# A change to a kernel

A Trainium2 kernel in raw Bass. Each change is traced through the code before it is run; then its result is given, and at the end why.

## The inputs

From the reference program:

~~~python
D_MODEL = 1024
BATCH = 1
SEQ = 256
DEPTH = 2
CTX_LEN = 256
GRID_W = 64
MLA_HEADS = 8
QK_NOPE_DIM = 64
QK_ROPE_DIM = 32
QK_HEAD_DIM = QK_NOPE_DIM + QK_ROPE_DIM
V_HEAD_DIM = 64
Q_LORA_RANK = 256
KV_LORA_RANK = 128
MLA_OUT = MLA_HEADS * V_HEAD_DIM
CONV_DIM = 512
CONV_K = 3
IN_SPLITS = [Q_LORA_RANK,
             Q_LORA_RANK + KV_LORA_RANK,
             Q_LORA_RANK + KV_LORA_RANK + QK_ROPE_DIM,
             Q_LORA_RANK + KV_LORA_RANK + QK_ROPE_DIM + CONV_DIM,
             Q_LORA_RANK + KV_LORA_RANK + QK_ROPE_DIM + 2 * CONV_DIM]
D_IN = Q_LORA_RANK + KV_LORA_RANK + QK_ROPE_DIM + 3 * CONV_DIM
KV_COL_START = Q_LORA_RANK
KV_COL_END = Q_LORA_RANK + KV_LORA_RANK + QK_ROPE_DIM
MIX_WIDTH = MLA_OUT + CONV_DIM
D_FF = 2816
N_MOD = 9
ROPE_BASE = 10000.0
EPS = 1e-6
Q_BLOCK = 128
ATTN_SCALE = 1.0 / math.sqrt(QK_HEAD_DIM)
HEAD_DIM = 64
ROPE_THETA = 10000.0
NEG_INF = -1e30
NA_HEADS = 8
NA_WIN_H = 8
NA_WIN_W = 16
DIFF_HEADS = 4
SWA_BLOCK = 128
def setup_inputs(seed=0):
    out = dict(first_inputs(seed))
    for name, value in second_inputs(seed + 1).items():
        if name != "x":
            out[name + "_2"] = value
    return out
def setup_inputs(seed=0):
    import zlib
    import numpy as np
    out = dict(_drawn_inputs(seed))
    spreads = {}
    factors = {'ctx': 3.274,
     'b_ada': 2.979,
     'q_norm_w': 8.0,
     'kv_norm_w': 8.0,
     'norm1_g_2': 5.319,
     'norm2_g_2': 4.097,
     'na_rpb_2': 8.0,
     'diff_lambda_2': 4.436,
     'diff_subln_g_2': 4.998,
     'swa_sink_2': 8.0}
    for name, (base, spread) in spreads.items():
        noise = np.random.default_rng([zlib.crc32(name.encode()), seed]).standard_normal(out[name].shape)
        drawn = base * np.exp(spread * noise) if base else spread * noise
        out[name] = __import__('jax').numpy.asarray(drawn.astype(out[name].dtype))
    for name, factor in factors.items():
        out[name] = (out[name] * factor).astype(out[name].dtype)
    return out
~~~

## The kernel

This version passes the check below. Parts that the changes do not touch are left out, as marked.

~~~python
from contextlib import ExitStack
from functools import lru_cache
import concourse.bass as bass
import numpy as np
from concourse import mybir
F32 = mybir.dt.float32
F32R = mybir.dt.float32r
U32 = mybir.dt.uint32
ALU = mybir.AluOpType
ACT = mybir.ActivationFunctionType
AX = mybir.AxisListType.X
P = 128
D = 1024
KC = D // P
# ... lines 15 to 19 left out
FC = FF // P
# ... lines 21 to 41 left out
PH, NKEYS, TOPK = 8, 128, 16
# ... lines 43 to 46 left out
SLOTS = 8
UNIT = 2048
# ... lines 49 to 64 left out
    at, out = 0, {}
# ... lines 66 to 137 left out
    before = [k for k in range(q) if row_buffer(k) == row_buffer(q)]
# ... lines 139 to 141 left out
    before = row_before(q)[0]
# ... lines 143 to 237 left out
        self.eng, self.sem, self.n = eng, sem, 0
# ... lines 239 to 252 left out
def build(nc, d, out_dram, stop=None):
    plan = Plan()
    lay, n_params = param_layout()
    with ExitStack() as ctx:
        sb = lambda name, shape: ctx.enter_context(nc.sbuf_tensor(name, shape, F32))
        sem = lambda name: ctx.enter_context(nc.semaphore(name))
# ... lines 259 to 261 left out
        def high_low(name, shape, at, floats=0):
            return nc.alloc_sbuf_tensor_at(name, shape, F32R, offset=at + 4 * floats)
        ring, ring_at = placed("weight_ring", [P, SLOTS, UNIT])
# ... lines 265 to 292 left out
            def take(*shape):
                n = int(np.prod(shape))
                v = work[:, at[0]:at[0] + n]
                at[0] += n
                assert at[0] <= WORK, at[0]
                if len(shape) > 1:
                    names = "abcd"[:len(shape)]
                    v = v.rearrange(f"p ({' '.join(names)}) -> p {' '.join(names)}", **dict(zip(names, shape)))
                return v
            return take
        ident, iota = param("ident"), param("iota")
        neg_lam, lam_tmp, sub_gain = small[:, 0:1], small[:, 1:8], small[:, 8:9]
        cond_rows = param("bias")[:, 0:2 * D].rearrange("p (b k) -> p b k", b=2)
        mod_product = param("bias")[:, 2 * D:3 * D]
        square_sum, norm_scale, table_out = small[:, 56:60], small[:, 60:64], small[:, 15:16]
        row_max, neg_max, row_sum, row_inv, sink_exp = (small[:, 16 + 8 * i:24 + 8 * i] for i in range(5))
        ones_ready, lam_sums, lam_exps = sem("ones_ready"), sem("lam_sums"), sem("lam_exps")
        params_loaded, x_loaded, ctx2_loaded = sem("params_loaded"), sem("x_loaded"), sem("ctx2_loaded")
        tables_loaded, gains_ready = sem("tables_loaded"), sem("gains_ready")
        squares_made, squares_added = sem("squares_made"), sem("squares_added")
        slot_full = [sem(f"slot_full{s}") for s in range(SLOTS)]
        panel_done = sem("panel_done")
        passed = {e: sem(f"{e}_passed") for e in ("pe", "act", "dve", "pool")}
        dve_step, pool_step = sem("dve_step"), sem("pool_step")
        cond_ready, rows_copied, rows_turned, mods_ready = sem("cond_ready"), sem("rows_copied"), sem("rows_turned"), sem("mods_ready")
        cond_rows_loaded, bias_loaded, mod_units_read = sem("cond_rows_loaded"), sem("bias_loaded"), sem("mod_units_read")
        products_made = sem("products_made")
        h_turned, rows_half, rows_made, index_ready = sem("h_turned"), sem("rows_half"), sem("rows_made"), sem("index_ready")
        rows_gathered = [sem(f"rows_gathered{b}") for b in range(2 * ROW_BUFFERS + 1)]
        picked_done, picked_gelu, picked_turned = sem("picked_done"), sem("picked_gelu"), sem("picked_turned")
        rows_summed, first_rows, second_rows = sem("rows_summed"), sem("first_rows"), sem("second_rows")
        sums_turned = sem("sums_turned")
        squares_ready, root_ready, scaled_ready = sem("squares_ready"), sem("root_ready"), sem("scaled_ready")
        x_added, summed, inverse_ready, table_ready = sem("x_added"), sem("summed"), sem("inverse_ready"), sem("table_ready")
        normed = sem("normed")
        h_rounded, h_split = sem("h_rounded"), sem("h_split")
        up_rounded, up_split, up_split_dve = sem("up_rounded"), sem("up_split"), sem("up_split_dve")
        down_rounded, down_split, down_split_dve = sem("down_rounded"), sem("down_split"), sem("down_split_dve")
        hidden_made, hidden_rounded, hidden_ready = sem("hidden_made"), sem("hidden_rounded"), sem("hidden_ready")
        values_half = sem("values_half")
        parts_rounded, parts_split = sem("parts_rounded"), sem("parts_split")
# ... lines 334 to 340 stand in the diff
        lora_ready, conv_input, conv_ready = sem("lora_ready"), sem("conv_input"), sem("conv_ready")
        scores_done, max_ready, exp_done = sem("scores_done"), sem("max_ready"), sem("exp_done")
        probs_turned, turned_copied = sem("probs_turned"), sem("turned_copied")
        outs_done, rows_ready = sem("outs_done"), sem("rows_ready")
        inverses_ready, pairs_scaled = sem("inverses_ready"), sem("pairs_scaled")
        sub_squared, sub_rooted, sub_scaled = sem("sub_squared"), sem("sub_rooted"), sem("sub_scaled")
        keys_scored, picks_ready = sem("keys_scored"), sem("picks_ready")
        softmax_in, softmax_out, routed_copied = sem("softmax_in"), sem("softmax_out"), sem("routed_copied")
        marks_ready, marks_weighted = sem("marks_ready"), sem("marks_weighted")
        gates_done, gates_copied = sem("gates_done"), sem("gates_copied")
        gates_stored = [sem(f"gates_stored{b}") for b in range(2)]
        gates_loaded = [sem(f"gates_loaded{b}") for b in range(2)]
        gelu_ready = sem("gelu_ready")
        gelu_stored = [sem(f"gelu_stored{b}") for b in range(2)]
        gelu_loaded = [sem(f"gelu_loaded{b}") for b in range(4)]
        result_ready, out_stored = sem("result_ready"), sem("out_stored")
        stages = []
        stages.append(("mods", "mods", dict(rounds=EARLY)))
        for l in range(2):
            m1 = lambda v, l=l: mod1[:, l, v * KC:(v + 1) * KC, :]
            last = TL if l == 1 else T
            stages.append(("norm", f"norm1_{l}", dict(t=T, gain=gain1[:, l, 0], shift=m1(0))))
            stages.append(("ffn", f"ffn1_{l}", dict(t=T, n=1, l=l, gate=gate1[:, l, 0])))
            stages.append(("norm", f"norm2_{l}", dict(t=T, gain=gain1[:, l, 1], shift=m1(3))))
            stages.append(("mix", f"mix_{l}", dict(t=last, l=l, gate=gate1[:, l, 1])))
            stages.append(("norm", f"norm3_{l}", dict(t=last, gain=gain1[:, l, 2], shift=m1(6))))
            stages.append(("ffn", f"ffn2_{l}", dict(t=last, n=2, l=l, gate=gate1[:, l, 2])))
        stages.append(("final", "final1", dict(gain=param("final1"))))
        for l, name in ((0, "even"), (1, "odd")):
            m2 = lambda v, l=l: mod2[:, l, v * KC:(v + 1) * KC, :]
            last = TL if l == 1 else T
            stages.append(("norm", f"{name}_norm", dict(t=T, gain=gain2[:, l, 0], shift=m2(0))))
            stages.append((name, name, dict(t=last, gate=m2(2))))
            stages.append(("norm", f"peer_norm_{l}", dict(t=last, gain=gain2[:, l, 1], shift=m2(3))))
            stages.append(("peer", f"peer_{l}", dict(t=last, l=l, gate=m2(5))))
        stages.append(("final", "final2", dict(gain=param("final2"))))
        if stop is not None:
            stages = stages[:stop]
        norm_of = {}
        for i, (kind, name, s) in enumerate(stages):
            if kind in ("norm", "final"):
# ... lines 382 to 385 left out
                if kind == "norm":
                    s["next"] = stages[i + 1][1:]
                norm_of[stages[i - 1][1]] = name, s
        counts = dict(norm=0, added=0, ffn=0, free=4, square=0, root=0, lora=0, conv=0, tile=0, out=0, mod=0,
                      peer=0, ptile=0, rtile=0, parts=0, scaled=0, normed=0, rounds=0, keys=0, context=0, pv=0, summed=0, joined=0)
# ... lines 391 to 518 left out
        hidden_high = high_low("hidden_high", [P, 2, 2, T], work_at, peer_high_at)
        hidden_low = high_low("hidden_low", [P, 2, 2, T], work_at, peer_high_at + 4 * T)
        first_hidden = high_low("first_hidden", [P, 4, TL], work_at, down_at + 4 * D)
        first_high = high_low("first_high", [P, DENSE[0]], work_at, down_ats[0] + 4 * D)
        first_low = high_low("first_low", [P, DENSE[0]], work_at, first_low_at)
        assert down_at + 4 * D + 4 * TL <= peer_high_at and down_ats[0] + 4 * D + DENSE[0] <= peer_high_at
        def hidden_parts(l, m, k):
            if l == 0 and m == k == 0:
                return first_high[:, :], first_low[:, :]
            if l == 1 and m == 0:
                return first_hidden[:, 2 * k, :], first_hidden[:, 2 * k + 1, :]
            return hidden_high[:, m % 2, k, 0:DENSE[l]], hidden_low[:, m % 2, k, 0:DENSE[l]]
        third_high = dict(
            ffn=high_low("third_ffn", [P, UNIT], work_at, (FC - 4) * T), mix=high_low("third_mix", [P, UNIT], work_at, shared_at + 2 * HEADS * T),
            even=high_low("third_even", [P, UNIT], work_at, shared_at + 8 * T), odd=high_low("third_odd", [P, UNIT], work_at, odd_high_at + KC * T),
            pee=high_low("third_peer", [P, UNIT], work_at, gelu_at))
        assert UNIT == 4 * T and gelu_at + UNIT <= WORK
        def gates_in(l, g):
            return gate_first[g % 2] if l == 0 else gate_rest[:, g % 2, 0:DENSE[1] // BLOCK]
        out_rows = work[:, 2 * T:2 * T + 2 * D].rearrange("p (a b) -> p a b", a=2)
        picked_tokens = slice(PICKED * P, PICKED * P + P)
        picked_h = work[:, peer_high_at:peer_high_at + KC * T].rearrange("p (k t) -> p k t", k=KC)[:, :, picked_tokens]
        picked_sum = h[:, :, picked_tokens]
        pick_at = gelu_at + 4 * DENSE[0]
        picked_acts, pick_gates, pick_at_f = (work[:, pick_at + k * P:pick_at + k * P + P] for k in range(3))
        pick_index = work[:, pick_at + 3 * P:pick_at + 4 * P].bitcast(U32)
        assert pick_at + 4 * P <= WORK
        def picked_row(q):
            b = row_buffer(q)
            if b == 2 * ROW_BUFFERS:
                return work[:, row0 - D:row0]
            row = work[:, row0 + b * D:row0 + b * D + D] if b < ROW_BUFFERS else params[:, (b - ROW_BUFFERS) * D:(b - ROW_BUFFERS + 1) * D]
            return row
        assert lay["bias"] == (0, ROW_BUFFERS * D)
        def gelu_in(l, m, k):
            return (gelu_nears[l] if m % 4 < 2 else gelu_far)[:, m % 2, k, 0:DENSE[l]]
        def head_half(ap, n, c, cols):
            return ap[64 * n:64 * n + 64, c, cols]
        def high_of(name):
            return dict(ffn=(h_high, in_high), mix=(mix_h_high, mix_w_high), even=(even_h_high, mixer_w_high),
                        odd=(odd_h_high, mixer_w_high), pee=(peer_h_high, query_w_high))["even" if name == "even" else name[:3]]
        def unit_high(name, k):
# ... lines 561 to 566 stand in the diff
            first = dict(mix="in_{}", even="even_in", odd="odd_in", peer="peer_q_{}")[name.split("_")[0]]
            return plan.unit0[first.format(s.get("l"))] + k
        def squares_of(name, s, k):
            if s["before"] in ("mods", "final"):
                return h[:, k, :]
            if not s["joined"]:
                return work[:, k % 2 * T:k % 2 * T + T]
            if k in (0, KC - 1):
                return h[:, KC - 1, :] if s["before"] == "ffn" else work[:, 0:T]
            return ps[4 + k % 2][:, :] if s["before"] == "ffn" else work[:, (1 + k % 2) * T:(2 + k % 2) * T]
        def job(q, k, nk, v, scale, prep=None):
            return dict(q=q, k=k, nk=nk, v=v, scale=scale, prep=prep)
        def q_tiles(ap, n0):
            return [ap(slice(n0 + P * t, n0 + P * t + P)) for t in range(2)]
        def mla_jobs(t):
            jobs, dsts = [], []
            for n0, keys, kbs in ((0, slice(0, T), range(4)), (TL, CTX, range(2, 4)))[:1 if t == TL else 2]:
                for hd in range(HEADS):
                    jobs.append(job(q_tiles(lambda c, hd=hd: mla_q[0:QK, hd, c], n0), mla_k[0:QK, hd, keys],
                                    128 * len(kbs), [mla_v[:, kb, VD * hd:VD * hd + VD] for kb in kbs], QK ** -0.5))
                dsts += [h[:, c, n0:n0 + TL] for c in range(HEADS // 2)]
            return jobs, dsts, []
        def even_jobs():
            jobs, dsts, subs = [], [], []
            regions = ((0, slice(0, T), range(4)), (TL, CTX, range(2, 4)))
            for n0, keys, kbs in regions:
                for hd in range(DIFF_H):
                    for m in range(2):
                        jobs.append(job(q_tiles(lambda c, hd=hd, m=m: head_half(df_q, m, hd, c), n0),
                                        head_half(df_k, m, hd, keys), 128 * len(kbs),
                                        [df_v[:, kb, P * hd:P * hd + P] for kb in kbs], HD ** -0.5))
                    subs.append(h[:, 4 + hd, n0:n0 + TL])
            for n0, keys, kbs in regions:
                for hd in range(NA_H):
                    jobs.append(job(q_tiles(lambda c, hd=hd: head_half(na_q, hd % 2, hd // 2, c), n0),
                                    head_half(na_k, hd % 2, hd // 2, keys), 128 * len(kbs),
                                    [na_v[:, kb, HD * hd:HD * hd + HD] for kb in kbs], 1.0, ("na", hd) if n0 == 0 else None))
                dsts += [h[:, c, n0:n0 + TL] for c in range(NA_H // 2)]
            return jobs, dsts, subs
        def odd_jobs():
            jobs = []
            for hd in SWA_ORDER:
# ... lines 609 to 647 left out
        at = {}
        for i, (kind, name, s) in enumerate(stages):
            at[name] = dict(counts)
            at[name]["stage"] = i
            if kind == "mods":
                counts["mod"] += len(s["rounds"])
# ... lines 654 to 660 left out
            if kind == "norm":
                counts["normed"] += KC
            if kind in ("ffn", "mix", "even", "odd", "peer"):
                counts["added"] += KC
                counts["rounds"] += dict(ffn=FC, mix=8, even=12, odd=6, peer=8)[kind]
# ... lines 666 to 692 left out
        def _(sp):
# ... lines 694 to 699 left out
            def load(u):
# ... lines 701 to 705 left out
                sp.dma_start(ring[:, u % SLOTS, 0:w], d[stream][index]).then_inc(slot_full[u % SLOTS], 16)
# ... lines 707 to 766 left out
            while u < len(plan.loads) and plan.loads[u][0] in names:
                name = plan.loads[u][0]
                if u == plan.in_unit["ffn1_0"][2]:
                    sp.dma_start(params[:, 0:first], d["params"][:, 0:first]).then_inc(tables_loaded, 16)
                if u == plan.in_unit["ffn1_1"][2]:
                    sp.wait_ge(mod_units_read, sum(BESIDE["ffn1_0"] + BESIDE["ffn2_0"]))
                    sp.dma_start(cond_rows, d["cond_rows"]).then_inc(cond_rows_loaded, 16)
                if u == plan.unit0["even_in"]:
                    sp.wait_ge(mod_units_read, len(plan.mod_read))
                    sp.dma_start(param("bias"), d["bias"]).then_inc(bias_loaded, 16)
                if u == plan.in_unit["ffn2_1"][0] and "final1" in names:
                    sp.wait_ge(normed, at["mix_1"]["normed"])
                    sp.dma_start(x[:, :, CTX], d["ctx_2"]).then_inc(ctx2_loaded, 16)
                if name.startswith("peer"):
                    l = int(name[-1])
                    peer_loads(name, l, T if l == 0 else TL)
                    u = plan.unit0[f"down_{l}"] + PAIRS
                else:
                    load(u)
                    u += 1
            if stop is None:
                sp.wait_ge(result_ready, 1)
            else:
                for e in passed:
                    sp.wait_ge(passed[e], len(stages))
            sp.dma_start(out_dram, h[:, :, LAT]).then_inc(out_stored, 16)
            sp.wait_ge(out_stored, 16)
        def barrier(eng, me, k, wait=True):
            eng.drain().then_inc(passed[me], 1)
            for other in passed:
                if other != me and wait:
                    eng.wait_ge(passed[other], k + 1)
        @block.tensor
        def _(pe):
            mm = nc.tensor.matmul
            def full(u):
                pe.wait_ge(slot_full[u % SLOTS], 16 * (u // SLOTS + 1))
            def block_of(u, j, width=P):
                return ring[:, u % SLOTS, j * width:(j + 1) * width]
            def panel(bank, u, j0, src, cols, n=KC):
                for kc in range(n):
                    i = mm(ps[bank][:, 0:cols], block_of(u, j0 + kc), src[:, kc, 0:cols], start=kc == 0, stop=kc == n - 1)
                i.then_inc(panel_done, 1)
            def first_products(name, s, blocks):
# ... lines 811 to 817 stand in the diff
                        for bank, k, j0, cols in blocks:
                            mm(ps[bank][:, 0:cols], w_high[:, k, w(j0 + kc)], high[:, kc, 0:cols], start=kc == 0, stop=False)
                    if kc:
                        pe.wait_ge(h_split, n0 + kc)
                        for bank, k, j0, cols in blocks:
                            mm(ps[bank][:, 0:cols], w_high[:, k, w(j0 + kc - 1)], h_low[:, kc - 1, 0:cols], start=False, stop=False)
                for bank, k, j0, cols in blocks:
                    pe.wait_ge(in_split, r0 + k + 1)
                    slot = weight_unit(name, s, k) % SLOTS
                    for kc in range(KC):
                        i = mm(ps[bank][:, 0:cols], ring_low[:, slot, w(j0 + kc)], high[:, kc, 0:cols], start=False, stop=kc == KC - 1)
                    i.then_inc(panel_done, 1)
            def split_product(dst, w_high, w_low, a_high, a_low, first, last):
                mm(dst, w_high, a_high, start=first, stop=False)
                mm(dst, w_high, a_low, start=False, stop=False)
                return mm(dst, w_low, a_high, start=False, stop=last)
            def mod_unit(u, kc):
                full(u)
                for j in range(TILES):
                    i = mm(ps[4][32 * j:32 * j + 2, :], cond[:, kc, :], ring[:, u % SLOTS, j * COLS:(j + 1) * COLS],
                           start=kc == 0, stop=kc == KC - 1, skip_group_check=True)
                i.then_inc(panel_done, 1)
            def turn_rows(name, k):
                m = at[name]["mod"] + k
                pe.wait_ge(rows_copied, m + 2)
                wait_for(pe, mods_ready, m - 1)
                for c in range(COLS // P):
                    i = nc.tensor.transpose(ps[5 + m % 2][:, c * P:(c + 1) * P], mod_rows[:, k % 2, c * P:(c + 1) * P], ident)
                i.then_inc(rows_turned, 1)
            def mods_stage(name, s):
                norm = norm_of[name][1]
                pe.wait_ge(cond_ready, 1)
                pe.wait_ge(rows_copied, 1)
                for kc in range(KC):
                    if kc == FIRST_SUMS:
                        pe.wait_ge(squares_ready, KC)
                        for tt in range(T // P):
                            i = mm(ps[norm["sum_bank"]][:, tt:tt + 1], h[:, 0, tt * P:tt * P + P], ones[:, 0:1],
                                   start=tt == 0, stop=True, skip_group_check=True)
                        i.then_inc(summed, KC)
                    if kc == FIRST_SCALE:
                        scale_columns(0, norm)
# ... lines 860 to 904 left out
            def ffn_stage(name, s):
                t, f0, o0, r0 = s["t"], at[name]["ffn"] * FC, at[name]["ffn"] * KC, at[name]["rounds"]
                def gate_up(u, f):
                    pe.wait_ge(pair_free, f0 + f + 3)
                    pe.wait_ge(in_split, r0 + f + 1)
                    for m in range(2):
                        for kc in range(KC):
                            w = slice((m * KC + kc) * P, (m * KC + kc + 1) * P)
                            o = split_product(ps[2 * (f % 2) + m][:, 0:t], unit_high(name, f)[:, w], ring_low[:, u % SLOTS, w],
# ... lines 914 to 917 left out
                for f in range(2, FC):
                    gate_up(weight_unit(name, s, f), f)
# ... lines 920 to 1038 left out
            def h_projections(name, s, specs, p=0):
                f0, r0 = at[name]["free"], at[name]["rounds"]
# ... lines 1041 to 1045 left out
                for k, j0, cols in specs:
                    pe.wait_ge(bank_free, f0 + p - 3)
                    pe.wait_ge(in_split, r0 + k + 1)
                    slot = weight_unit(name, s, k) % SLOTS
                    for kc in range(KC):
                        w = slice((j0 + kc) * P, (j0 + kc + 1) * P)
                        o = split_product(ps[p % BANKS][:, 0:cols], unit_high(name, k)[:, w], ring_low[:, slot, w],
# ... lines 1053 to 1056 left out
            def value_rows(name, s, k0, width, p, tiles, half=None, bank0=None):
                f0, r0, per = at[name]["free"], at[name]["rounds"], UNIT // width
# ... lines 1059 to 1062 left out
                for k in range(k0, k0 + KC // per):
                    pe.wait_ge(in_split, r0 + k + 1)
                    slot = weight_unit(name, s, k) % SLOTS
                    for tt in tiles:
                        tok = slice(tt * P, tt * P + P)
                        for i in range(per):
                            kc, w = (k - k0) * per + i, slice(i * width, i * width + width)
                            o = split_product(ps[(bank0 + tt) % BANKS][:, 0:width], high[:, kc, tok], h_low[:, kc, tok],
                                              unit_high(name, k)[:, w], ring_low[:, slot, w], kc == 0, kc == KC - 1)
# ... lines 1072 to 1075 left out
            def mix_stage(name, s):
# ... lines 1077 to 1088 left out
                for c in range(HEADS // 2):
                    pe.wait_ge(bank_free, f0 + p - BANKS + 1)
                    mm(ps[p % BANKS][:, :], ring[:, u % SLOTS, c * P:c * P + P], mla_ckv,
                       start=True, stop=True).then_inc(panel_done, 1)
                    p += 1
                for tt in range(4):
                    pe.wait_ge(bank_free, f0 + p - BANKS + 1)
                    mm(ps[p % BANKS][:, 0:CONV], mla_ckv[:, tt * P:tt * P + P], ring[:, u % SLOTS, CONV:2 * CONV],
# ... lines 1097 to 1127 left out
            def peer_stage(name, s):
                l, t, f0 = s["l"], s["t"], at[name]["free"]
                t0, r0 = at[name]["ptile"], at[name]["rtile"]
# ... lines 1131 to 1155 left out
                def turn_picks(j, dense):
                    pe.wait_ge(picks_ready, t0 + j + 1)
                    wait_for(pe, routed_copied, r0 + dense)
# ... lines 1159 to 1240 left out
                pe.wait_ge(routed_copied, r0 + t // P)
# ... lines 1242 to 1247 left out
                for k in range(KC):
                    sums_behind(name, k)
            pe.wait_ge(ones_ready, 1)
            pe.wait_ge(params_loaded, 16)
            kinds = dict(mods=mods_stage, norm=norm_stage, final=norm_stage, ffn=ffn_stage, mix=mix_stage,
                         even=even_stage, odd=odd_stage, peer=peer_stage)
            for i, (kind, name, s) in enumerate(stages):
                kinds[kind](name, s)
                barrier(pe, "pe", i, wait=False)
        @block.scalar
        def _(act):
            A = nc.scalar.activation
            def round_unit(name, s, k):
                u = weight_unit(name, s, k)
                act.wait_ge(slot_full[u % SLOTS], 16 * (u // SLOTS + 1))
                if name == "even" and k == 10:
                    act.wait_ge(values_half, 1)
                elif k > 2:
                    act.wait_ge(panel_done, plan.loads[weight_unit(name, s, k - 2 if k != 4 else 1)][4])
                A(unit_high(name, k), ring[:, u % SLOTS, :], ACT.Copy).then_inc(in_rounded, 1)
            def square(name, s, k):
                t, kc = s.get("t", TL), s["order"][k]
                if s["before"] == "final":
                    act.wait_ge(scaled_ready, at[name]["scaled"] - KC + k + 1)
                    act.wait_ge(ctx2_loaded, 16)
                else:
                    act.wait_ge(x_added, at[name]["added"] - KC + k + 1)
                    if not s["joined"] and k >= 2:
                        act.wait_ge(summed, at[name]["summed"] + k - 1)
                    if s["joined"] and k == KC - 1:
                        act.wait_ge(summed, at[name]["summed"] + 1)
                    elif s["joined"] and k >= 3:
                        act.wait_ge(squares_added, at[name]["joined"] + k - 2)
                A(squares_of(name, s, k)[:, 0:t], x[:, kc, 0:t], ACT.Square).then_inc(squares_ready, 1)
            def square_behind(name, k):
                if name in norm_of and 0 <= k < KC:
                    square(*norm_of[name], k)
            def load_roots(name):
                wait_for(act, table_ready, at[name]["norm"] - ("final1" in at and at[name]["stage"] > at["final1"]["stage"]))
                A(table_out, eps[:, 0:1], ACT.Sqrt).then_inc(table_ready, 1)
            def norm_stage(name, s):
                t, tiles = s.get("t", TL), slice(0, s.get("t", TL) // P)
# ... lines 1290 to 1302 stand in the diff
                    for kc in range(KC):
                        act.wait_ge(scaled_ready, at[name]["scaled"] + kc + 1)
                        for half in range(t // TL):
                            c = slice(half * TL, half * TL + TL)
                            i = A(h[:, kc, c], h[:, kc, c], ACT.Identity, bias=s["shift"][:, kc, half:half + 1],
                                  scale=s["gain"][:, kc, half:half + 1])
                        i.then_inc(normed, 1)
                        act.wait_ge(normed, at[name]["normed"] + kc + 1)
                        A(high[:, kc, 0:t], h[:, kc, 0:t], ACT.Copy).then_inc(h_rounded, 1)
                    round_unit(*s["next"], 2)
            def ffn_stage(name, s):
                t, f0, p0 = s["t"], at[name]["ffn"] * FC, plan.panel0[name]
                o0, q0 = at[name]["ffn"] * KC, p0 + 2 * FC
                def round_out(v):
                    u = plan.out_unit[name][v]
                    act.wait_ge(slot_full[u % SLOTS], 16 * (u // SLOTS + 1))
                    if v >= 2:
                        if v % 2:
                            act.wait_ge(panel_done, q0 + v // 2)
                        else:
                            act.wait_ge(out_half, o0 + v // 2)
                    A(out_part(v), ring[:, u % SLOTS, 0:FH * P], ACT.Copy).then_inc(out_rounded, 1)
                def round_chunk(f):
                    if f in (0, 20):
                        act.wait_ge(pair_free, f0 + FC + 3)
                    if f == 1:
                        act.wait_ge(pair_free, f0 + FC + 4)
                    if f == 12:
                        act.wait_ge(out_half, o0 + 1)
                    A(ffn_high(f)[:, 0:t], ffn_hidden[:, f, 0:t], ACT.Copy).then_inc(ffn_rounded, 1)
                for f in range(FC):
                    act.wait_ge(panel_done, p0 + 2 * f + 1)
                    act.wait_ge(pair_free, f0 + f + 3)
                    A(ffn_silu[:, f % 2, 0:t], ps[2 * (f % 2)][:, 0:t], ACT.Silu).then_inc(silu_ready, 1)
                    k = unit_behind(2 * f + 2)
                    if k is not None and k < FC:
                        round_unit(name, s, k)
                    if name in ("ffn1_0", "ffn1_1") and f == 0:
                        if name == "ffn1_0":
                            act.wait_ge(tables_loaded, 16)
                        else:
                            act.wait_ge(cond_rows_loaded, 16)
# ... lines 1345 to 1369 left out
            def round_proj(name, dc):
                u = proj_unit(name, dc)
                act.wait_ge(slot_full[u % SLOTS], 16 * (u // SLOTS + 1))
                if dc >= proj_buffers(name):
                    act.wait_ge(panel_done, proj_panel(name) + dc - proj_buffers(name) + 1)
                A(proj_weights(name, dc), ring[:, u % SLOTS, dc % 2 * D:dc % 2 * D + D], ACT.Copy).then_inc(proj_rounded, 1)
# ... lines 1376 to 1449 left out
            def mix_stage(name, s):
                t, f0 = s["t"], at[name]["free"]
                round_unit(name, s, 3)
                round_unit(name, s, 4)
# ... lines 1454 to 1456 left out
                round_unit(name, s, 5)
                root(name, 0, mla_rq[:, 0:t], 8, 8 % BANKS, t, QRANK)
                root(name, 1, mla_rkv[:, :], 9, 9 % BANKS, T, KVRANK)
                for k in range(6, 8):
                    round_unit(name, s, k)
# ... lines 1462 to 1478 left out
            def mixer_stage(name, s):
                for k in range(3, 12 if name == "even" else 6):
                    round_unit(name, s, k)
                attention(name)
                out_stage(name)
            def peer_stage(name, s):
# ... lines 1485 to 1490 left out
                def round_up(n):
                    u = plan.up_unit[l, n // 2]
                    act.wait_ge(slot_full[u % SLOTS], 16 * (u // SLOTS + 1))
                    if n >= 3:
                        act.wait_ge(panel_done, p0 + 16 + up[n - 3] + 1)
                    A(up_high[:, n % 3, :], ring[:, u % SLOTS, n % 2 * D:n % 2 * D + D], ACT.Copy).then_inc(up_rounded, 1)
# ... lines 1497 to 1514 left out
                for k in range(3, 8):
                    round_unit(name, s, k)
# ... lines 1517 to 1562 left out
                def round_pair(m):
                    u = ud + m
                    act.wait_ge(slot_full[u % SLOTS], 16 * (u // SLOTS + 1))
                    if m >= 2:
                        act.wait_ge(panel_done, q0 + m - 1)
                    for k in (1, 0):
                        A(down_high[:, m % 2, k, :], ring[:, u % SLOTS, k * D:k * D + D], ACT.Copy).then_inc(down_rounded, 1)
# ... lines 1570 to 1611 left out
        def _(dve):
# ... lines 1613 to 1616 left out
            def take_rounds(name, rounds, first=0):
                for k, r in enumerate(rounds, first):
# ... lines 1619 to 1625 left out
            def mods_stage(name, s):
# ... lines 1627 to 1639 left out
                take_rounds(name, s["rounds"])
# ... lines 1641 to 1644 left out
            def mod_sums(name, slot):
                for u in plan.mod_unit[name][slot]:
                    chunk = PER_ROUND * len(EARLY) + 2 * (plan.mod_read[u] - 1)
                    dve.wait_ge(slot_full[u % SLOTS], 16 * (u // SLOTS + 1))
                    dve.wait_ge(cond_ready, 2 if chunk < 2 * MOD1 * KC else 3)
                    for c in range(2):
                        w = ring[:, u % SLOTS, c * D:c * D + D]
                        wait_for(dve, products_made, 2 * (plan.mod_read[u] - 1) + c)
                        V.scalar_tensor_tensor(mod_product, w, 1.0, cond_rows[:, 0, :], ALU.mult, ALU.mult,
                                               accum_out=mods[:, chunk + c, 0:1]).then_inc(products_made, 1)
                        i = V.scalar_tensor_tensor(w, w, 1.0, cond_rows[:, 1, :], ALU.mult, ALU.mult,
                                                   accum_out=mods[:, chunk + c, 1:2])
                    i.then_inc(mod_units_read, 1)
            def add_biases(units, first, last):
                dve.wait_ge(mod_units_read, units)
                link(V.tensor_tensor(mods[:, first:last, :], mods[:, first:last, :], spread(bias_all[:, first:last], 2, 2), ALU.add))
            def half_gate(l, n):
                gate = mod1[:, l, (3 * n + 2) * KC:(3 * n + 3) * KC, :]
                return V.tensor_scalar(gate1[:, l, n], gate, 1.0 if n == 1 else 0.5, None, ALU.mult)
            def norm_gains(l, gains, gates):
                m = mod1[:, l].rearrange("p (v c) b -> p v c b", c=KC)
                w = param("norm_w", l=2, n=3, c=KC)[:, l]
                for n in gains:
                    steps.count(V.scalar_tensor_tensor(gain1[:, l, n], m[:, 3 * n + 1], 1.0, spread(w[:, n], 2, 2), ALU.add, ALU.mult))
                for n in gates:
                    steps.count(half_gate(l, n))
                steps.wait()
            def second_gains():
                for l in range(2):
                    m = mod2[:, l].rearrange("p (v c) b -> p v c b", c=KC)
                    for n, w in enumerate(("norm1", "norm2")):
                        steps.count(V.scalar_tensor_tensor(gain2[:, l, n], m[:, 3 * n + 1], 1.0,
                                                           spread(param(w, l=2, c=KC)[:, l], 2, 2), ALU.add, ALU.mult))
                lam = param("lam", a=4, b=HD)
                part = h[:, KC - 1, 0:2 * HD]
                for k in range(2):
                    steps.count(V.tensor_tensor(part[:, k * HD:(k + 1) * HD], lam[:, 2 * k], lam[:, 2 * k + 1], ALU.mult))
                steps.wait()
                V.tensor_reduce(lam_tmp[:, 0:2], part.rearrange("p (a b) -> p a b", a=2), AX, ALU.add).then_inc(lam_sums, 1)
            def attention_params():
                dve.wait_ge(lam_exps, 1)
                link(V.tensor_tensor(lam_tmp[:, 4:5], lam_tmp[:, 3:4], lam_tmp[:, 2:3], ALU.subtract))
                steps.count(V.tensor_scalar(neg_lam, lam_tmp[:, 4:5], -LAM_INIT, None, ALU.add))
                steps.count(V.tensor_scalar(sub_gain, param("subln"), 1.0 - LAM_INIT, None, ALU.mult))
# ... lines 1689 to 1697 stand in the diff
                dve.wait_ge(h_rounded, at[name]["normed"] - KC + kc + 1)
                V.tensor_tensor(h_low[:, kc, 0:t], h[:, kc, 0:t], high_of(name)[0][:, kc, 0:t].bitcast(F32), ALU.subtract)\
                    .then_inc(h_split, 1)
            def norm_stage(name, s):
# ... lines 1702 to 1707 stand in the diff
                    dve.wait_ge(panel_done, plan.panel0[name] + 1)
                if "shift" in s:
                    for kc in range(KC):
                        if not first:
                            V.tensor_tensor(h[:, kc, 0:t], x[:, kc, 0:t], r, ALU.mult).then_inc(scaled_ready, 1)
                        if kc == 1:
                            split_unit(*s["next"], 0)
                        if kc >= 2:
                            split_chunk(s["next"][0], kc - 2, t)
                        if kc == 5:
                            split_unit(*s["next"], 1)
                    split_chunk(s["next"][0], KC - 2, t)
                    split_chunk(s["next"][0], KC - 1, t)
                    split_unit(*s["next"], 2)
                else:
                    dst = x if name == "final1" else h
                    for kc in s["order"]:
                        V.scalar_tensor_tensor(dst[:, kc, 0:t], x[:, kc, 0:t], s["gain"][:, kc:kc + 1], r,
                                               ALU.mult, ALU.mult).then_inc(scaled_ready, 1)
                    if name == "final2":
                        dve.wait_ge(scaled_ready, at[name]["scaled"] + KC)
                        dve.drain().then_inc(result_ready, 1)
            def add_to_x(src_bank, gate, kc, t):
                for half in range(t // TL):
                    c = slice(half * TL, half * TL + TL)
                    i = V.scalar_tensor_tensor(x[:, kc, c], ps[src_bank][:, c], gate[:, kc, half:half + 1], x[:, kc, c],
                                               ALU.mult, ALU.add)
                return i
            def join_squares(name, k):
                if name in norm_of and 1 <= k < KC - 1:
                    name, s = norm_of[name]
                    t, total = s.get("t", TL), squares_of(name, s, 0)
                    dve.wait_ge(squares_ready, at[name]["square"] + k + 1)
                    wait_for(dve, squares_added, at[name]["joined"] + k - 1)
                    V.tensor_tensor(total[:, 0:t], total[:, 0:t], squares_of(name, s, k)[:, 0:t], ALU.add).then_inc(squares_added, 1)
            def ffn_stage(name, s):
                t, f0, p0 = s["t"], at[name]["ffn"] * FC, plan.panel0[name]
                o0 = at[name]["ffn"] * KC
                def split_out(v):
                    slot = plan.out_unit[name][v] % SLOTS
                    dve.wait_ge(out_rounded, 2 * o0 + v + 1)
                    V.tensor_tensor(ring_low[:, slot, 0:FH * P], ring[:, slot, 0:FH * P], out_part(v).bitcast(F32), ALU.subtract)\
# ... lines 1750 to 1799 left out
            def split_proj(name, dc):
                slot, w = proj_unit(name, dc) % SLOTS, slice(dc % 2 * D, dc % 2 * D + D)
                dve.wait_ge(proj_rounded, at[name]["parts"] + dc + 1)
                V.tensor_tensor(ring_low[:, slot, w], ring[:, slot, w], proj_weights(name, dc).bitcast(F32), ALU.subtract)\
# ... lines 1804 to 1904 left out
            def mix_stage(name, s):
                l, t, r0 = s["l"], s["t"], at[name]["root"]
# ... lines 1907 to 1924 left out
                dve.wait_ge(root_ready, r0 + 1)
                V.reciprocal(mla_rq[:, 0:t], mla_rq[:, 0:t]).then_inc(bank_free, 1)
                dve.wait_ge(root_ready, r0 + 2)
# ... lines 1928 to 2012 left out
            def peer_stage(name, s):
# ... lines 2014 to 2017 left out
                b0, e0, r0 = at[name]["peer"], at[name]["peer"] * NKEYS, at[name]["rtile"]
# ... lines 2019 to 2046 left out
                for j, tt in enumerate(ORDER[l]):
# ... lines 2048 to 2092 left out
                    if j - (l == 0) > 0:
                        dve.wait_ge(routed_copied, r0 + j - (l == 0))
# ... lines 2095 to 2111 left out
                dve.wait_ge(routed_copied, r0 + DENSE[l] // P)
# ... lines 2113 to 2123 left out
                def split_up(n):
# ... lines 2125 to 2127 left out
                    subtract(ring_low[:, slot, w], ring[:, slot, w], up_high[:, n % 3, :]).then_inc(up_split_dve, 1)
# ... lines 2129 to 2152 left out
                def split_down(m):
                    slot = (ud + m) % SLOTS
                    dve.wait_ge(down_rounded, e0 + 2 * m + 2)
                    subtract(ring_low[:, slot, 0:D], ring[:, slot, 0:D], down_highs[l][:, m % 2, 0, :]).then_inc(down_split_dve, 1)
# ... lines 2157 to 2203 left out
        def _(pool):
# ... lines 2205 to 2227 left out
            def peer_stage(name, s):
# ... lines 2229 to 2239 left out
                for n in range(NKEYS):
                    if n not in beside:
# ... lines 2242 to 2244 left out
                        G.tensor_tensor(ring_low[:, slot, w], ring[:, slot, w], up_high[:, n % 3, :].bitcast(F32), ALU.subtract)\
# ... lines 2246 to 2250 left out
                for m in range(PAIRS):
                    slot = (ud + m) % SLOTS
                    pool.wait_ge(down_rounded, e0 + 2 * m + 1)
                    G.tensor_tensor(ring_low[:, slot, D:], ring[:, slot, D:], down_highs[l][:, m % 2, 1, :].bitcast(F32), ALU.subtract)\
# ... lines 2255 to 2373 left out
    for name, (at, size) in lay.items():
# ... lines 2375 to 2388 left out
~~~

## The check

Each version is built for the chip and then run in the instruction-level simulator with its race detector on. The run must end, and the outputs must be finite and agree with the reference within bounds. A version can fail by a data race, a semaphore race, a deadlock, NaN or inf, wrong values, a read of memory that it has not written, or a refusal by the build. The simulator fills memory that was never written with NaN and refuses most reads of bytes that still belong to an earlier tile.

## Change 1, to the kernel above

~~~diff
--- before.py
+++ after.py
@@ -334,7 +334,7 @@
         proj_rounded, proj_split = sem("proj_rounded"), sem("proj_split")
         ffn_rounded, ffn_split = sem("ffn_rounded"), sem("ffn_split")
         out_rounded, out_split, out_half = sem("out_rounded"), sem("out_split"), sem("out_half")
-        in_rounded, in_split = sem("in_rounded"), sem("in_split")
+        in_rounded, in_split, second_rounded = sem("in_rounded"), sem("in_split"), sem("second_rounded")
         silu_ready, pair_free = sem("silu_ready"), sem("pair_free")
         bank_free, keys_copied = sem("bank_free"), sem("keys_copied")
         context_copied, values_copied = sem("context_copied"), sem("values_copied")
@@ -561,6 +561,8 @@
             if k == 2:
                 return third_high["even" if name == "even" else name[:3]][:, :]
             return high_of(name)[1][:, k % 2, :]
+        def units_rounded(name, k):
+            return at[name]["rounds"] - at[name]["normed"] // KC + max(k, 1) + 1
         def weight_unit(name, s, k):
             if name[:3] == "ffn":
                 return plan.in_unit[name][k]
@@ -811,7 +813,8 @@
                 r0, n0 = at[name]["rounds"], at[name]["normed"] - KC
                 high, w_high = high_of(name)
                 w = lambda j: slice(j * P, j * P + P)
-                pe.wait_ge(in_rounded, r0 + 2)
+                pe.wait_ge(in_rounded, units_rounded(name, 0))
+                pe.wait_ge(second_rounded, at[name]["normed"] // KC)
                 for kc in range(KC + 1):
                     if kc < KC:
                         pe.wait_ge(h_rounded, n0 + kc + 1)
@@ -1290,13 +1293,11 @@
                 if s["before"] == "final":
                     for k in range(KC):
                         square(name, s, k)
-                if "next" in s:
-                    round_unit(*s["next"], 0)
                 if s["before"] != "mods":
                     act.wait_ge(summed, at[name]["summed"] + (2 if s["joined"] else KC))
                     A(square_sum[:, tiles], ps[s["sum_bank"]][:, tiles], ACT.Sqrt, bias=eps[:, 0:1], scale=1.0 / D).then_inc(root_ready, 1)
                 if "next" in s:
-                    round_unit(*s["next"], 1)
+                    round_unit(*s["next"], 0)
                     if s["before"] == "mods":
                         act.wait_ge(gains_ready, 1)
                     high = high_of(s["next"][0])[0]
@@ -1689,9 +1690,16 @@
                 b = param("bias", h=NA_H * 6, c=GRID)
                 dve.wait_ge(bias_loaded, 16)
                 steps.count(V.tensor_tensor(b, b, spread(param("near"), 1, NA_H * 6), ALU.add))
+            def round_second(name, s):
+                u = weight_unit(name, s, 1)
+                dve.wait_ge(slot_full[u % SLOTS], 16 * (u // SLOTS + 1))
+                V.tensor_copy(unit_high(name, 1), ring[:, u % SLOTS, :]).then_inc(second_rounded, 1)
             def split_unit(name, s, k):
                 u = weight_unit(name, s, k)
-                dve.wait_ge(in_rounded, at[name]["rounds"] + k + 1)
+                if k == 1:
+                    dve.wait_ge(second_rounded, at[name]["normed"] // KC)
+                else:
+                    dve.wait_ge(in_rounded, units_rounded(name, k))
                 V.tensor_tensor(ring_low[:, u % SLOTS, :], ring[:, u % SLOTS, :], unit_high(name, k).bitcast(F32), ALU.subtract)\
                     .then_inc(in_split, 1)
             def split_chunk(name, kc, t):
@@ -1702,6 +1710,8 @@
                 t, tiles = s.get("t", TL), s.get("t", TL) // P
                 r = ps[s["scale_bank"]][:, 0:t]
                 first = s["before"] == "mods"
+                if "next" in s:
+                    round_second(*s["next"])
                 if not first:
                     dve.wait_ge(root_ready, at[name]["root"] + 1)
                     V.reciprocal(norm_scale[:, 0:tiles], square_sum[:, 0:tiles]).then_inc(inverse_ready, 1)
~~~

### Trace

1. The hunks in order.
 - Hunk 1 adds the semaphore `second_rounded`.
 - Hunk 2 adds `units_rounded(name, k)`, a target for `in_rounded` that leaves unit 1 out.
 - Hunk 3 replaces PE's wait `in_rounded >= r0 + 2` with two waits, one on each semaphore.
 - Hunk 4 removes ACT's rounding of unit 1, and moves its rounding of unit 0 from before the `summed` wait to after the root.
 - Hunk 5 adds `round_second` on DVE (`unit_high(name, 1)` from ring slot `u % 8`) and changes the waits of `split_unit`.
 - Hunk 6 calls `round_second` at the top of DVE's `norm_stage`, before the `root_ready` wait.

2. Are the new counts right? `counts["normed"] += KC` happens only for kind "norm", and `at[name]` is copied before a stage adds its own. At `ffn1_0`, normed = 8 and rounds = 0. ACT now increments `in_rounded` for units 0, 2, 3, and so on. `units_rounded(.., 0)` = 0 - 1 + 1 + 1 = 1, which is unit 0. For k=2 it is 0 - 1 + 2 + 1 = 2, which is unit 2's increment. For k=3 it gives 3, also right. FF is 2816, so FC = 22; the last unit, k=21, gives 21, and ACT has made 21 increments by then.

3. Next stage, `mix_0`: normed = 16 and rounds = 22. The previous stage left `in_rounded` at 21. k=0 gives 22 - 2 + 2 = 22, the first new increment. k=2 gives 23, and k=7 gives 28, after 7 increments in all (8 units less one). `ffn2_0`: rounds = 30, normed = 24, k=0 gives 29, which is 28 + 1. A late case, `even`: earlier work stages are six (ffn, mix, ffn, twice), so rounds = 2·(22 + 8 + 22) = 104 and normed = 56. ACT has made 104 - 6 = 98. k=0 gives 104 - 7 + 2 = 99, and k=11 gives 109 = 98 + 11. The final stages add neither count, so they shift nothing.

4. Does `second_rounded` match? One increment comes per norm stage, because `"next"` is set only under `if kind == "norm"`. The target `at[name]["normed"] // KC` is 1 for `ffn1_0`, 2 for `mix_0` and 7 for `even`. DVE is its only incrementer and ACT the only one seen on `in_rounded`, so one target is met by one increment. Waits on `in_rounded` in left-out lines cannot be checked. Every printed one is converted, and the printed PE waits inside stages use `in_split`.

5. Does `in_split` keep its order? DVE still issues split 0 (at kc 1), split 1 (at kc 5), then split 2. ACT's unit 0 now comes after the root. Split 0 waits on it with `units_rounded(name, 0)`. DVE passes root_ready, inverse and scaling before that without needing ACT's rounding. ACT's rounding waits only for slot_full, and its next needs are gains_ready or scaled_ready, which DVE supplies for kc 0 before split 0. No cycle appears there.

6. Is split 1 safe on the same engine? The Trainium skill (VectorE page) says program order does not make a same-engine read-after-write safe. `dve.wait_ge(second_rounded, at[name]["normed"] // KC)` waits for the copy's completion before `V.tensor_tensor` reads it.

7. Can DVE hang at `slot_full` for unit 1? It now waits at the head of the norm stage. Unit 1's slot was held by the load eight earlier. That load belongs to earlier stages. The special SP waits printed sit at unit 2 of `ffn1_1`, unit 0 of `even_in` and unit 0 of `ffn2_1`. The last needs `normed >= at["mix_1"]["normed"]`, reached in norm2_1. The `even_in` one needs `mod_units_read` at its full count, and the printed increments of it are in `mod_sums`, tied to ffn-era work. None needs what DVE does later in the same norm stage. SP lines 694 to 766 are left out.

8. Write-after-write and write-after-read on `unit_high(name, 1)`, previous stage side: DVE reaches `norm_stage` after its own drain in `barrier`, and after the `add_to_x` calls of the work stages before it, which read PE's last products. So prior readers of these work bytes are likely finished.

9. Same stage: PE's sums may still be reading squares, since DVE no longer stands behind the root. Could `w_high[:, 1, :]` lie on them? Where `before` is mods or final the squares are in `h`. Joined after an ffn they are in `h` or PSUM. Otherwise they are in work[0:2T], or joined in work[0:3T], with only 0:T still to be read by PE, as the joins of T:3T ran on DVE before the barrier. The addresses of the w_high tensors are left out. But the passing code wrote unit 0 on ACT before its `summed` wait, with squares from offset 0 outstanding. A disjoint unit 0 must therefore start above them, and unit 1 lies 2048 floats higher. If w_high is in another tensor it does not meet them either. This rests on the checked race freedom and the layout `[:, k % 2, :]`.

10. After mods, the old ACT ran unit 0 and unit 1 back to back directly after its own drain in `barrier`, with no `summed` wait in the norm stage; DVE writing at the head of its own norm stage likely meets no new overlap with other engines either, but its waits before that are in left-out lines. DVE's own operations ahead of it wrote gains and mods, not the high weights.

11. Later overwrite: ACT's unit 3 writes slot 1 again. It waits `panel_done` for unit 1's last panel. PE finished that panel after `in_split` r0 + 2, which DVE raised after both the copy and its read. The chain orders DVE's write before ACT's. Unit 4 reuses slot 0 behind the same wait, and unit 2 uses `third_high`.

12. PE reads `w_high[:, 0]` and `w_high[:, 1]` in `first_products`. Both have explicit waits, one per writer. Other PE uses wait on `in_split`, which follows both.

13. Ring slot of unit 1: DVE's read precedes its split on the same data, and PE's final panel follows `in_split`. A reload governed by that panel cannot overtake the copy.

14. Is the copy legal? F32 SBUF source, F32R SBUF destination, both [P, 2048]. DVE already writes F32R `ring_low` from `tensor_tensor`, so it may produce the type. Whether the copy rounds exactly as ACT's Copy does, the Trainium skill does not say. The low half is the difference from the stored high, so a small difference in rounding is compensated. The fp32 copy can enter a two-port mode and block GpSimd, which costs time only.

15. Semaphores: the printed names with their lists come to roughly 130 to 150, under the 256 on the core, of which some are reserved, so one more likely fits.

16. Weighing: counts, single incrementers, and the write's neighbours all close on the printed lines. The riskiest new access is DVE's early write of `unit_high(name, 1)`. It is closed towards PE by `pe.wait_ge(second_rounded, at[name]["normed"] // KC)`. Residual doubt lies in left-out `in_rounded` waits and unseen addresses. The forecast is a pass.

Verdict before the run: it passes the check (chance of passing: 84 in 100).

### Result

The version passed the check. It also gave the right result on a Trainium2 chip.

## Why change 1 passed

A near version failed with a semaphore race:

~~~text
SemaphoreRace: Activation (I-27600) increments semaphore 180:in_rounded from 2 to 3 and is not ordered after DVE (I-33878)'s wait for it >= 2, which can be met by DVE (I-33876) (incremented it to 2) and also by this update: on hardware the wait may pass after either.
~~~

From that version to this one:

~~~diff
--- before.py
+++ after.py
@@ -335,5 +335,5 @@
         ffn_rounded, ffn_split = sem("ffn_rounded"), sem("ffn_split")
         out_rounded, out_split, out_half = sem("out_rounded"), sem("out_split"), sem("out_half")
-        in_rounded, in_split = sem("in_rounded"), sem("in_split")
+        in_rounded, in_split, second_rounded = sem("in_rounded"), sem("in_split"), sem("second_rounded")
         silu_ready, pair_free = sem("silu_ready"), sem("pair_free")
         bank_free, keys_copied = sem("bank_free"), sem("keys_copied")
@@ -562,4 +562,6 @@
                 return third_high["even" if name == "even" else name[:3]][:, :]
             return high_of(name)[1][:, k % 2, :]
+        def units_rounded(name, k):
+            return at[name]["rounds"] - at[name]["normed"] // KC + max(k, 1) + 1
         def weight_unit(name, s, k):
             if name[:3] == "ffn":
@@ -812,5 +814,6 @@
                 high, w_high = high_of(name)
                 w = lambda j: slice(j * P, j * P + P)
-                pe.wait_ge(in_rounded, r0 + 2)
+                pe.wait_ge(in_rounded, units_rounded(name, 0))
+                pe.wait_ge(second_rounded, at[name]["normed"] // KC)
                 for kc in range(KC + 1):
                     if kc < KC:
@@ -1691,8 +1694,11 @@
                 u = weight_unit(name, s, 1)
                 dve.wait_ge(slot_full[u % SLOTS], 16 * (u // SLOTS + 1))
-                V.tensor_copy(unit_high(name, 1), ring[:, u % SLOTS, :]).then_inc(in_rounded, 1)
+                V.tensor_copy(unit_high(name, 1), ring[:, u % SLOTS, :]).then_inc(second_rounded, 1)
             def split_unit(name, s, k):
                 u = weight_unit(name, s, k)
-                dve.wait_ge(in_rounded, at[name]["rounds"] + max(k, 1) + 1)
+                if k == 1:
+                    dve.wait_ge(second_rounded, at[name]["normed"] // KC)
+                else:
+                    dve.wait_ge(in_rounded, units_rounded(name, k))
                 V.tensor_tensor(ring_low[:, u % SLOTS, :], ring[:, u % SLOTS, :], unit_high(name, k).bitcast(F32), ALU.subtract)\
                     .then_inc(in_split, 1)
~~~

The delicate place is the order of two roundings on two engines. DVE makes `round_second` at the top of `norm_stage`, while ACT rounds unit 0 and later unit 2. No printed wait orders DVE's copy against unit 0. In the norm stage after mods, where DVE's loop raises no `scaled_ready`, none orders unit 2 after DVE's copy or its waits either.

The near version let both increment `in_rounded`. The message shows it: a DVE wait for `in_rounded` >= 2 was met by DVE I-33876, yet Activation I-27600, which raises 2 to 3, is not ordered after that wait. The wait is likely that of `split_unit`, whose target `rounds + max(k, 1) + 1` is 2 in the first ffn; I-33876 is likely the copy, and I-27600 likely the rounding of unit 2. Two ACT increments could reach 2 without the DVE copy. The message states the rule: a wait must not be satisfiable by a different, unordered increment.

Here `V.tensor_copy(...).then_inc(second_rounded, 1)` gives DVE its own semaphore. `units_rounded` subtracts one per norm stage, so `in_rounded` counts only ACT's units: 1 for unit 0 in `ffn1_0`, 22 in `mix_0`, 99 in `even`. PE waits on both semaphores at the head of `first_products`, and `split_unit` waits on `second_rounded` for k = 1, which also covers the same-engine read after write.

The trace in hindsight. The forecast was right. Steps 2 to 4 decided it: separate single incrementers, and targets that recount correctly. Step 15 is false: "roughly 130 to 150". The printed names and lists give 118 plus `2 * ROW_BUFFERS + 1`; the bias view of 3 * D makes `ROW_BUFFERS` 3, so 125, and 126 with the new one. Steps 7, 8, 9, 10 and 13 rested partly on left-out lines: SP's load waits, DVE's barrier call, the addresses of the high buffers and what DVE does earlier. The pass settles for the simulator the doubts on unseen `in_rounded` waits, buffer overlap, slot waits and the rounding of the DVE copy; the chip run gave the right result too.

To carry over. When part of a counted sequence moves to another engine, check that no wait on the shared semaphore can be met by either engine's unordered increments. If the moved part gets its own semaphore, recount every target of the old one across several stages.
